# A change to a kernel

A Trainium2 kernel in raw Bass. Each change is traced through the code before it is run; then its result is given, and at the end why.

## The inputs

From the reference program:

~~~python
D_MODEL = 1024
BATCH = 1
SEQ = 256
DEPTH = 4
CHUNK = 64
N_MIXERS = 3
A_HEADS = 16
A_HEAD_DIM = D_MODEL // A_HEADS
A_LEFT_CHUNKS = 8
A_BAND = (A_LEFT_CHUNKS + 1) * CHUNK
A_REL_CLIP = 128
B_HEADS = 4
B_KEY_DIM = D_MODEL // 2
B_VAL_DIM = D_MODEL
B_HK = B_KEY_DIM // B_HEADS
B_HV = B_VAL_DIM // B_HEADS
B_GATE_RANK = 16
B_GATE_TAU = 16.0
C_HEADS = 8
C_HEAD_DIM = D_MODEL // (2 * C_HEADS)
C_Q_BLOCK = 128
T5_BUCKETS = 32
T5_MAX_DIST = 128
FFN_HIDDEN = ((8 * D_MODEL + 3 * 256 - 1) // (3 * 256)) * 256
DN_ALPHA = (2.0 * DEPTH) ** 0.25
DN_BETA = (8.0 * DEPTH) ** -0.25
N_A = (DEPTH + 2) // 3
N_B = (DEPTH + 1) // 3
N_C = DEPTH // 3
LN_EPS = 1e-5
RMS_EPS = 1e-6
DEPTH_2 = 1
N_MEM = 256
A_HEADS_2 = 8
A_HEAD_DIM_2 = 64
A_WIDTH = A_HEADS_2 * A_HEAD_DIM_2
IDX_HEADS = 8
IDX_DIM = 64
TOPK_MAX = 256
Q_BLOCK = 128
CONV_WIDTH = 512
CONV_K = 3
X_HEADS = 4
X_HEAD_DIM = D_MODEL // X_HEADS
D_FF = 2816
ROPE_THETA = 10000.0
EPS = 1e-6
_drawn_inputs = setup_inputs
def setup_inputs(seed=0):
    out = dict(first_inputs(seed))
    for name, value in second_inputs(seed + 1).items():
        if name != "x":
            out[name + "_2"] = value
    return out
def setup_inputs(seed=0):
    import zlib
    import numpy as np
    out = dict(_drawn_inputs(seed))
    spreads = {}
    factors = {'a_rel_bias': 4.552,
     'b_b_g': 3.72,
     'b_g_norm': 6.476,
     'c_lam_q2': 3.849,
     'c_lam_k2': 2.903,
     'c_g_norm': 7.308,
     'ffn2_pre_g_2': 2.928,
     'ffn2_post_g_2': 4.27}
    for name, (base, spread) in spreads.items():
        noise = np.random.default_rng([zlib.crc32(name.encode()), seed]).standard_normal(out[name].shape)
        drawn = base * np.exp(spread * noise) if base else spread * noise
        out[name] = __import__('jax').numpy.asarray(drawn.astype(out[name].dtype))
    for name, factor in factors.items():
        out[name] = (out[name] * factor).astype(out[name].dtype)
    return out
~~~

## The kernel

This version passes the check below. Parts that the changes do not touch are left out, as marked.

~~~python
import math
from contextlib import ExitStack
import numpy as np
import concourse.bass as bass
from concourse import mybir
F32 = mybir.dt.float32
F32R = mybir.dt.float32r
ALU = mybir.AluOpType
ACT = mybir.ActivationFunctionType
AX = mybir.AxisListType
P = 128
D = 1024
S = 256
NB = S // P
KD = D // P
CH = 64
# ... lines 17 to 29 left out
A_H = 16
C_H = 8
# ... lines 32 to 38 left out
HEADS = (0, 2, 1, 3)
# ... lines 40 to 43 left out
    def next(self, *events):
        self.count += self.step
        for event in events:
            if self.counting:
                assert event not in self.value, event
                self.value[event] = self.count
            assert self.value[event] == self.count, event
        return self.sem, self.step
    def at(self, event):
        return self.sem, (self.value.get(event, 1) if self.counting else self.value[event])
# ... lines 54 to 57 left out
        return self
    wait_ge = then_inc = matmul = transpose = activation = tensor_tensor = tensor_scalar = step
    scalar_tensor_tensor = tensor_copy = tensor_reduce = reduce_max = reduce_sum = reciprocal = step
    tensor_tensor_reduce = bn_stats = bn_aggr = max = match_replace = tensor_tensor_scan = memset = dma_start = step
# ... lines 62 to 67 stand in the diff
    with ExitStack() as ctx:
        def signal(name, step=1):
            s = Signal(ctx.enter_context(nc.semaphore(name)), step)
            signals.append(s)
# ... lines 72 to 75 left out
        psum_full = signal("psum_full")
        turned = signal("turned")
        w_hi_full = signal("w_hi_full")
        x_hi_full = signal("x_hi_full")
        act_step = signal("act_step")
        w_lo_full = signal("w_lo_full")
        x_lo_full = signal("x_lo_full")
        dve_step = signal("dve_step")
        pool_step = signal("pool_step")
# ... lines 85 to 103 left out
        xT = [sbuf("xT_hi", [P, KD, S], F32R), sbuf("xT_lo", [P, KD, S], F32R)]
        ident = sbuf("ident", [P, P])
# ... lines 106 to 111 left out
        bank = [ctx.enter_context(nc.psum_tensor(f"bank{i}", [P, 1024], F32)) for i in range(4)]
        def half(i):
            return bank[i // 2][:, 512 * (i % 2):512 * (i % 2) + 512]
        units, first = [], {}
        def unit(w, row0, rows, c0, cols):
            src = w[row0:row0 + rows, c0:c0 + cols].rearrange("(t p) c -> p t c", p=P)
            units.append((src, rows // P, cols))
        def units_cols(w, c0, n, rows=D):
            for c in range(n):
                unit(w, 0, rows, c0 + c * 256, 256)
        def units_rows(w, rows, c0=0):
# ... lines 123 to 134 left out
        for st in STAGES:
# ... lines 136 to 146 left out
            elif st == "c":
                units_qkv(ins["c_w_qkv"][0])
                units_rows(ins["c_w_o"][0], D)
            elif st[0] == "f":
                w = ins["ffn_w_gate_up"][int(st[1])]
                units_ffn(w, 0, w, FF, ins["ffn_w_down"][int(st[1])])
            elif st[0] == "g":
                n = f"ffn{st[1]}"
                units_ffn(ins[f"{n}_w1_2"][0], 0, ins[f"{n}_w3_2"][0], 0, ins[f"{n}_w2_2"][0])
            elif st == "d":
                w = ins["w_in_2"][0]
                units_rows(w, D, 0)
                unit(w, 0, D, 1024, 200)
# ... lines 160 to 167 stand in the diff
                units_cols(w, 0, 4)
                units_rows(w, D, D)
                units_cols(ins["xattn_w_q_2"][0], 0, 4)
                units_rows(ins["xattn_w_o_2"][0], D)
# ... lines 172 to 174 left out
        def unit_halves(n):
            _, tiles, cols = units[n]
            return slice(0, tiles // 2 * cols), slice(tiles // 2 * cols, tiles * cols)
# ... lines 178 to 202 left out
        class Gla:
            def __init__(self, scope):
                arr = lambda name, shape: sbuf(f"b_{name}", shape, scope=scope)
                self.qT, self.kT = arr("qT", [P, 4, S]), arr("kT", [P, 4, S])
                self.v, self.rs = arr("v", [P, NB, D]), arr("silu_r", [P, NB, D])
                self.z, self.la, self.t1 = arr("gate", [P, 4, S]), arr("log_a", [P, 4, S]), arr("tmp", [P, 4, S])
                self.keep = arr("keep", [P, S])
                self.dec = arr("decay", [P, 4, S // CH])
                self.kd = arr("k_dec", [P, NB, 4, P])
                self.state = arr("state", [P, 2, 4, 256])
                self.g1, self.g2, self.bg = arr("g1", [P, KD, 16]), arr("g2", [16, 512]), arr("bg", [P, 4])
                self.low = arr("low", [16, S])
                self.gn = arr("gn", [P, 256])
        class Dsa:
            def __init__(self, scope):
                arr = lambda name, shape, dt=F32: sbuf(f"d_{name}", shape, dt, scope)
# ... lines 219 to 225 stand in the diff
                self.aT = [arr(f"oT_{k}", [P, 4, S], F32R) for k in ("hi", "lo")]
                self.top8 = arr("top8", [P, 8])
                self.cw = arr("conv_w", [P, 4, 3])
                self.sig = arr("sig_ga", [P, KD, S])
                self.relu = self.soft.p[:, 1]
                flat = self.rope[:, :, :].rearrange("p b n -> p (b n)")
                self.gate_b = flat[:, 0:4 * S].rearrange("p (t n) -> p t n", n=S)
                self.gate_c = flat[:, 4 * S:4 * S + 4 * (S + 2)].rearrange("p (t n) -> p t n", n=S + 2)
                self.sigb = work[:, :, :].rearrange("p b d -> p (b d)").rearrange("p (t n) -> p t n", n=S)
        class Cross:
            def __init__(self, scope):
                arr = lambda name, shape, dt=F32: sbuf(f"x_{name}", shape, dt, scope)
# ... lines 238 to 241 left out
        at = {}
        mem_scope = ExitStack()
        for st in STAGES:
# ... lines 245 to 270 left out
        acc = [[half(2 * b + c) for c in range(2)] for b in range(NB)]
        closing = {}
        for st in STAGES:
# ... lines 274 to 283 left out
        before = dict(zip(STAGES, ("in", *STAGES[:-1])))
# ... lines 285 to 300 left out
        def with_fills(jobs, start, fills):
            left = list(start)
# ... lines 303 to 317 left out
        def tensor_program(e):
# ... lines 319 to 323 left out
                        e.wait_ge(*s.at(event))
                    emptied[k] = []
            def take(u, t):
                part = u, 2 * t // units[u][1]
# ... lines 328 to 345 stand in the diff
                    width = min(512, cols - 512 * c)
                    if width <= 0:
                        continue
                    for t in range(tiles):
                        if later and t == 4:
                            later()
                        take(u, t)
                        for i, (ai, wi) in enumerate(PASSES):
                            mm = e.matmul(psums[c][:, 0:width], x[ai][:, k0 + t, b * P:(b + 1) * P], w[wi][:, t, 512 * c:512 * c + width],
                                          start=opens and t == 0 and i == 0, stop=closes and t == tiles - 1 and i == 2)
                if events:
                    mm.then_inc(*psum_full.next(*events))
            def turn(src, key, banks, tiles, ready):
                for q in range(0, tiles, 4):
                    n = min(4, tiles - q)
                    bk = banks[(q // 4) % len(banks)]
# ... lines 362 to 364 left out
                    for j in range(n):
                        tr = e.transpose(half(bk)[:, j * P:(j + 1) * P], src[:, (q + j) * P:(q + j + 1) * P], ident[:, :])
                    tr.then_inc(*turned.next((key, q // 4)))
# ... lines 368 to 378 left out
            def x_ready(st, b, q):
                e.wait_ge(*x_lo_full.at(((before[st], b), q)))
            def ext_products(*keys):
                for key in keys:
                    bk = ext_bank[key]
                    e.wait_ge(*tables_full[key].at(key))
                    clear(bk)
                    if key == "c":
                        mm = e.matmul(half(bk)[0:C_H, :], tab_c, sel_c, start=True, stop=True)
                    else:
                        for k, n in enumerate((P, P, 1)):
                            mm = e.matmul(half(bk)[0:A_H, :], tab_a[int(key[1])][0:n, k, :], sel_a[0:n, k, :], start=k == 0, stop=k == 2)
                    mm.then_inc(*psum_full.next(("ext", key)))
                    emptied[bk] = [(dve_step, ("ext", key))]
            def opening(st, x, ready, second, evacuated):
                u0 = first[st] if st != "x" else first[st] + 4
                clear(0, 1)
                for s in range(4):
                    if s % 2 == 0:
                        ready(0, s // 2)
                    if s == 3:
                        second()
                    rows(u0 + s, x, 0, 2 * s, acc[0], s == 0, s == 3, [(st, "open", 0)] if s == 3 else [])
                clear(2, 3)
                for s in range(4):
                    if s % 2 == 0:
                        ready(1, s // 2)
                    rows(u0 + s, x, 1, 2 * s, acc[1], s == 0, s == 3, [("unit", u0 + s)] + [(st, "open", 1)] * (s == 3))
                for b in range(NB):
                    for c in range(2):
                        emptied[2 * b + c] = [(evacuated(c), (st, "v", b, c))]
            def close(st, x, ready, done=(), between=()):
                u0, total, base = closing[st]
                psums = [[half(base + 2 * b + c) for c in range(2)] for b in range(NB)]
                tail = tail_of(st)
                between = list(between)
                if not done:
                    clear(*range(base, base + 4))
                for s in range(total):
                    if s not in tail and (s, 1) not in done:
                        for b in range(NB):
                            ready(s, b)
                            rows(u0 + s, x, b, 2 * s, psums[b], s == 0, False, [("unit", u0 + s)] if b else [])
                left = [[s for s in tail if (s, b) not in done] for b in range(NB)]
                for c in range(2):
                    for s in left[0]:
                        ready(s, 0)
                        rows(u0 + s, x, 0, 2 * s, psums[0], s == 0, s == total - 1, [(st, "acc", 0, c)] if s == left[0][-1] else [], [c])
                for c in range(2):
                    for s in left[1]:
                        if between:
                            between.pop(0)()
                        if c == 1 and s == left[1][-1]:
                            if st != STAGES[-1]:
                                hand_on(st, 0)
                        ready(s, 1)
                        rows(u0 + s, x, 1, 2 * s, psums[1], s == 0, s == total - 1,
                             [("unit", u0 + s)] * c + [(st, "acc", 1, c)] * (s == left[1][-1]), [c])
                for b in range(NB):
                    for c in range(2):
                        emptied[base + 2 * b + c] = [(dve_step, (st, "freed", b, c))]
            def ffn(st):
                f, u0 = at[st], first[st]
                for b in range(NB):
                    x_ready(st, b, 0)
                    clear(2 * b, 2 * b + 1)
                    for k in range(4):
                        ps = half(2 * b + k % 2)[:, 256 * (k // 2):256 * (k // 2) + 256]
                        names = [("unit", u0 + k)] if b else []
# ... lines 448 to 464 left out
                def ready(s, b):
                    if s < 2:
                        e.wait_ge(*x_lo_full.at(((st, "late", 1), 0)))
                    else:
                        e.wait_ge(*x_lo_full.at((st, "h", s)))
                close(st, f.hT, ready)
            def turn_p(st, n, slots, blocks):
                soft = at[st].soft
                e.wait_ge(*dve_step.at((st, "p", n)))
                for kb in range(blocks):
                    clear(6 + kb)
                    for i in range(slots):
                        tr = e.transpose(half(6 + kb)[:, i * P:(i + 1) * P], soft.p[:, n % 2, i, kb * P:(kb + 1) * P], ident[:, :])
                    tr.then_inc(*turned.next((st, "p", n, kb)))
                    emptied[6 + kb] = [(act_step, (st, "pT", n, kb))]
            def heads_to_rows(st, n, b, values_of):
                ps = half(6)[:, 0:2 * P].rearrange("p (t n) -> p t n", n=P)
                for sl in range(4):
                    pos = slice(64 * (HEADS[sl] % 2), 64 * (HEADS[sl] % 2) + 64)
                    for kb in range(b + 1):
                        mm = e.matmul(ps[pos, HEADS[sl] // 2, :], values_of(kb, HEADS[sl]), at[st].soft.pT[:, n % 2, kb, sl, :],
# ... lines 486 to 548 left out
            def mixer_b():
# ... lines 550 to 583 left out
                for b in range(NB):
                    clear(4 + b)
                    for h in range(4):
                        tr = e.transpose(half(4 + b)[:, h * P:(h + 1) * P], m.kT[:, h, b * P:(b + 1) * P], ident[:, :])
                    tr.then_inc(*turned.next((st, "kd", b)))
                    emptied[4 + b] = [(act_step, (st, "kd", b))]
                def chunk_kv(n):
# ... lines 591 to 596 left out
                    for h in range(4):
                        mm = e.matmul(bank[2 + n % 2][:, 256 * h:256 * h + 256], m.kd[at_rows, b, h, :], m.v[at_rows, b, 256 * h:256 * h + 256],
# ... lines 599 to 601 left out
                def readout(n):
# ... lines 603 to 608 left out
                    for h in range(4):
                        mm = e.matmul(bank[b][at_rows, 256 * h:256 * h + 256], m.qT[:, h, n * CH:(n + 1) * CH], m.state[:, n % 2, h, :],
                                      start=True, stop=True)
                    mm.then_inc(*psum_full.next((st, "read", n)))
# ... lines 613 to 625 left out
                def ready(s, b):
                    e.wait_ge(*x_lo_full.at(((st, "o", b), 1)))
                close(st, xT, ready)
            def mixer_d():
# ... lines 630 to 635 left out
                def step(i):
                    c = i // 2
                    half_F(u0 + 5 + c, i % 2, xT, 0, c % 4)
                    if i % 2:
                        emptied[c % 4] = [(dve_step if c in (10, 11) else act_step, (st, "F", c))]
                def to_features(b):
                    e.wait_ge(*dve_step.at((st, "rope", b)))
                    for k, c0 in enumerate((0, 640)):
                        clear(4 + k)
                        for t in range(4):
# ... lines 646 to 655 stand in the diff
                to_features(0)
                step(4)
                step(5)
                to_features(1)
                e.wait_ge(*act_step.at((st, "k", 1, 1)))
                i = 6
                for b in range(NB):
                    nk = P * (b + 1)
                    for g in range(2):
                        clear(4, 5)
                        for sl in range(4):
                            h = 4 * g + HEADS[sl]
                            pos = slice(64 * (h % 2), 64 * (h % 2) + 64)
                            mm = e.matmul(half(4 + sl // 2)[:, 256 * (sl % 2):256 * (sl % 2) + nk], m.qiT[pos, h // 2, b * P:(b + 1) * P], m.kiT[pos, 0:nk],
                                          start=True, stop=True)
                        mm.then_inc(*psum_full.next((st, "index", b, g)))
# ... lines 672 to 676 left out
                for what, n in order_d:
# ... lines 678 to 682 left out
                    if what == "score":
                        clear(4, 5)
                        for sl in range(4):
                            h = 4 * g + HEADS[sl]
                            pos = slice(64 * (h % 2), 64 * (h % 2) + 64)
                            mm = e.matmul(half(4 + sl // 2)[:, 256 * (sl % 2):256 * (sl % 2) + nk], m.qaT[pos, h // 2, b * P:(b + 1) * P], m.kaT[pos, 0:nk],
                                          start=True, stop=True)
                        mm.then_inc(*psum_full.next((st, "score", n)))
# ... lines 691 to 693 left out
                    elif what == "values":
                        clear(6)
                        e.wait_ge(*act_step.at((st, "pT", n, b)))
                        heads_to_rows(st, n, b, lambda kb, h: m.proj[:, kb, 576:640])
# ... lines 698 to 715 stand in the diff
                uo = closing[st][0]
                e.wait_ge(*x_lo_full.at((("mem", 1, 4), 0)))
                for c in range(4):
                    for i in range(2):
                        half_F(u0 + c, i, m.mT, 0, c)
# ... lines 721 to 725 left out
                for what, n in order_x:
# ... lines 727 to 731 left out
                    if what == "out":
                        s, b = n
                        e.wait_ge(*x_lo_full.at((st, "o", 2 * (s // 2) + b)))
# ... lines 735 to 739 left out
                    if what == "score":
                        e.wait_ge(*act_step.at((st, "q", 2 * g + 1)))
                        clear(4)
                        for q in range(2):
                            for k in range(2):
                                mm = e.matmul(half(4)[:, 256 * q:256 * q + 256], m.qT[:, 4 * g + 2 * q + k, b * P:(b + 1) * P], m.kT[:, 4 * g + 2 * q + k, :],
                                              start=k == 0, stop=k == 1)
                        mm.then_inc(*psum_full.next((st, "score", n)))
# ... lines 748 to 750 left out
                    elif what == "values":
# ... lines 752 to 755 left out
                        for q in range(2):
                            for d in range(2):
                                for kb in range(2):
                                    c0 = 256 * (2 * g + q) + d * P
                                    mm = e.matmul(half(5)[:, (2 * q + d) * P:(2 * q + d + 1) * P], m.v[:, kb, c0:c0 + P], m.soft.pT[:, n % 2, kb, q, :],
# ... lines 761 to 763 left out
                def ready(s, b):
# ... lines 765 to 779 left out
        def scalar_program(e):
            split = [0]
            def hi_to(n):
                while split[0] <= min(n, len(units) - 1):
                    u = split[0]
                    if u >= SPLIT_SLOTS:
                        e.wait_ge(*psum_full.at(("unit", u - SPLIT_SLOTS)))
                    e.wait_ge(*raw_full[u % RAW_SLOTS].at(u))
                    for k, sl in enumerate(unit_halves(u)):
                        e.activation(w_hi[u % SPLIT_SLOTS][:, sl], raw[u % RAW_SLOTS][:, sl], ACT.Copy).then_inc(*w_hi_full.next((u, k)))
                    split[0] += 1
# ... lines 791 to 822 left out
            def close(st, between=()):
                u0, total, _ = closing[st]
                tail = tail_of(st)
                for s in range(total):
                    if s not in tail and st not in began:
                        hi_to(u0 + s + 4)
                gather(st, 0, 0)
                gather(st, 0, 1)
                finish(st, 0)
                for step in between:
                    step()
                gather(st, 1, 0)
                if st != STAGES[-1]:
                    hand_on(st, 0)
                last = u0 + total + 3
                hi_to(last - len(tail) + 1)
                gather(st, 1, 1)
                hi_to(last - len(tail) + 2)
                finish(st, 1)
                hi_to(last)
# ... lines 843 to 942 left out
            def mixer_b():
# ... lines 944 to 980 left out
                for b in range(NB):
                    e.wait_ge(*turned.at((st, "kd", b)))
                    e.activation(m.kd[:, b, :, :], half(4 + b).rearrange("p (h n) -> p h n", n=P), ACT.Copy).then_inc(*act_step.next((st, "kd", b)))
# ... lines 984 to 994 left out
            def mixer_d():
                st, m, u0 = "d", at["d"], first["d"]
                hand_on(before[st], 1)
                def evacuate(b):
                    e.wait_ge(*psum_full.at((st, "open", b)))
                    for c in range(2):
                        e.activation(m.proj[:, b, 512 * c:512 * c + 512], acc[b][c], ACT.Copy).then_inc(*act_step.next((st, "v", b, c)))
                opening_units(st, evacuate)
                hi_to(u0 + 8)
                for b in range(NB):
                    e.wait_ge(*psum_full.at((st, "rest", b)))
                    e.activation(m.proj[:, b, 1024:1224], half(4 + b)[:, 0:200], ACT.Copy).then_inc(*act_step.next((st, "rest", b)))
                def step(i):
# ... lines 1008 to 1010 left out
                    ps = half(c % 4).rearrange("p (m n) -> p m n", n=S)
                    if c not in (10, 11):
                        e.wait_ge(*psum_full.at(("unit", u0 + 5 + c)))
                        q = c % 4
                        if c < 8:
                            a = e.activation((m.sig, m.sigb)[c // 4][:, 2 * q:2 * q + 2, :], ps, ACT.Sigmoid)
                        elif c < 10:
                            a = e.activation(m.gate_c[:, 2 * (c - 8):2 * (c - 8) + 2, 2:S + 2], ps, ACT.Copy)
                        else:
                            a = e.activation(m.gate_b[:, 2 * (c - 12):2 * (c - 12) + 2, :], ps, ACT.Copy)
# ... lines 1021 to 1031 stand in the diff
                    for k, dst in enumerate((m.kaT, m.kiT)):
                        e.wait_ge(*turned.at((st, "k", b, k)))
                        e.activation(dst[:, b * P:(b + 1) * P], half(6 + k)[:, 0:P], ACT.Copy).then_inc(*act_step.next((st, "k", b, k)))
                for i in range(4):
                    step(i)
# ... lines 1037 to 1060 left out
                for what, n in order_d:
# ... lines 1062 to 1065 left out
                    if what == "score":
                        exps(st, n, 4, P * (b + 1))
                    elif what == "turn":
                        copy_pT(st, n, 4, b + 1)
                    elif what == "values":
# ... lines 1071 to 1084 stand in the diff
                close(st, [lambda b=b, t0=t0: mem_turned(b, t0) for b in range(NB) for t0 in (0, 4)])
            def mixer_x():
                st, m, u0 = "x", at["x"], first["x"]
                uo = closing[st][0]
                for c in range(4):
                    e.wait_ge(*psum_full.at(("unit", u0 + c)))
                    e.activation(m.kT[:, 2 * c:2 * c + 2, :], half(c).rearrange("p (m n) -> p m n", n=S), ACT.Copy).then_inc(*act_step.next((st, "k", c)))
                    hi_to(u0 + c + 4)
                hand_on("d", 1)
                opening_units(st, lambda b: None)
                for what, n in order_x:
                    if what == "F":
                        if n % 2:
                            c = n // 2
                            e.wait_ge(*psum_full.at(("unit", u0 + 8 + c)))
                            e.activation(m.qT[:, 2 * c:2 * c + 2, :], half(c % 4).rearrange("p (m n) -> p m n", n=S), ACT.Copy).then_inc(*act_step.next((st, "q", c)))
# ... lines 1101 to 1114 left out
            e.dma_start(sel_c, ins["c_sel_t5"]).then_inc(*tables_full["c"].next())
            e.dma_start(tab_c, ins["t5_table"]).then_inc(*tables_full["c"].next("c"))
# ... lines 1117 to 1136 left out
        def vector_program(e):
            split = [0]
            def own():
                e.wait_ge(*dve_step.last())
            def lo_to(n):
                while split[0] <= min(n, len(units) - 1):
                    u = split[0]
                    for k, sl in enumerate(unit_halves(u)):
                        h, l = w_hi[u % SPLIT_SLOTS][:, sl], w_lo[u % SPLIT_SLOTS][:, sl]
                        e.wait_ge(*w_hi_full.at((u, k)))
                        e.tensor_tensor(l, raw[u % RAW_SLOTS][:, sl], h.bitcast(F32), ALU.subtract).then_inc(*w_lo_full.next((u, k)))
                    split[0] += 1
            def lower(lo, src, hi, event):
                e.wait_ge(*x_hi_full.at(event))
                e.tensor_tensor(lo, src, hi.bitcast(F32), ALU.subtract).then_inc(*x_lo_full.next(event))
            def turned_lo(dst, block, key, tiles, t0, banks, gain=None):
                for q in range(0, tiles, 4):
                    n = min(4, tiles - q)
                    ps = half(banks[(q // 4) % len(banks)])[:, 0:n * P].rearrange("p (t n) -> p t n", n=P)
                    hi = dst[0][:, t0 + q:t0 + q + n, block * P:(block + 1) * P]
                    lo = dst[1][:, t0 + q:t0 + q + n, block * P:(block + 1) * P]
# ... lines 1158 to 1244 left out
            def close(st, between=()):
                u0, total, _ = closing[st]
                tail = tail_of(st)
                for s in range(total):
                    if s not in tail and st not in began:
                        lo_to(u0 + s + 4)
                gather(st, 0, 0)
                gather(st, 0, 1)
                finish(st, 0)
                for step in between:
                    step()
                gather(st, 1, 0)
                if st != STAGES[-1]:
                    hand_on(st, 0)
                last = u0 + total + 3
                lo_to(last - len(tail) + 1)
                gather(st, 1, 1)
                lo_to(last - len(tail) + 2)
                finish(st, 1)
                lo_to(last)
# ... lines 1265 to 1452 left out
            def mixer_d():
# ... lines 1454 to 1512 left out
                for b in range(NB):
# ... lines 1514 to 1516 left out
                    for g in range(2):
                        e.wait_ge(*act_step.at((st, "relu", b, g)))
                        for sl in range(4):
                            wv = m.proj[:, b, 1216 + 4 * g + HEADS[sl]:1217 + 4 * g + HEADS[sl]]
                            own()
                            e.scalar_tensor_tensor(sc[:, 0:nk], m.relu[:, sl, 0:nk], wv, sc[:, 0:nk], op0=ALU.mult,
                                                   op1=ALU.add).then_inc(*dve_step.next(*([(st, "index", b, g)] if sl == 3 else [])))
# ... lines 1524 to 1546 left out
                e.wait_ge(*pool_step.at((st, "pad")))
                zc = m.qiT
                for k in range(4):
                    own()
                    e.tensor_scalar(zc[:, k, :], m.gate_c[:, k, 0:S], m.cw[:, k, 0:1], None, ALU.mult).then_inc(*dve_step.next())
                    for j in (1, 2):
                        own()
                        e.scalar_tensor_tensor(zc[:, k, :], m.gate_c[:, k, j:j + S], m.cw[:, k, j:j + 1], zc[:, k, :],
                                               op0=ALU.mult, op1=ALU.add).then_inc(*dve_step.next())
                own()
                e.wait_ge(*act_step.at((st, "F", 13)))
                e.tensor_tensor(zc[:, :, :], zc[:, :, :], m.gate_b[:, :, :], ALU.mult).then_inc(*dve_step.next((st, "conv")))
# ... lines 1559 to 1580 stand in the diff
                close(st, [lambda b=b, t0=t0: mem_turned(b, t0) for b in range(NB) for t0 in (0, 4)])
            def mixer_x():
                st, m, u0 = "x", at["x"], first["x"]
                uo = closing[st][0]
                lo_to(u0 + 7)
                hand_on("d", 1)
                def evacuate(b):
                    e.wait_ge(*psum_full.at((st, "open", b)))
                    for c in range(2):
                        e.tensor_copy(m.v[:, b, 512 * c:512 * c + 512], acc[b][c]).then_inc(*dve_step.next((st, "v", b, c)))
                opening_units(st, evacuate)
                for what, n in order_x:
# ... lines 1593 to 1602 left out
                    if what == "score":
                        if n == 0:
                            e.wait_ge(*pool_step.at((st, "none")))
# ... lines 1606 to 1628 left out
        def pool_program(e):
# ... lines 1630 to 1637 left out
            def ext_store(*keys):
                for key in keys:
                    e.wait_ge(*dve_step.at(("ext", key)))
                    e.dma_start(ext_dram[key], ext[key]).then_inc(*ext_full[key].next(key))
            def mask_bias(st):
                for b in range(NB):
                    c0 = b * P + P * (b + 1) - CH
                    e.wait_ge(*bias_full.at(st))
                    e.wait_ge(*pool_step.last())
                    ms = e.memset(at[st].bias[P - CH:P, :, c0:c0 + CH], MASKED)
                    ms.then_inc(*pool_step.next(*([(st, "bias")] * b)))
            e.memset(minus_half[:, :], -0.5).then_inc(*pool_step.next("half"))
            e.wait_ge(*pool_step.at("half"))
            for st in STAGES:
# ... lines 1652 to 1658 left out
                if st == "b":
                    keep = at[st].keep
                    e.wait_ge(*psum_full.at((before[st], "acc", 1, 1)))
                    e.wait_ge(*pool_step.last())
                    e.memset(keep[:, :], 1.0).then_inc(*pool_step.next())
                    e.wait_ge(*pool_step.last())
                    e.memset(keep[:, :].rearrange("p (n c) -> p n c", c=CH)[:, :, 0:1], 0.0).then_inc(*pool_step.next((st, "keep")))
                    for b in range(NB):
                        rsqrt(stats[:, b, 0:4], (st, "o mean", b), (st, "o rsqrt", b))
                if st == "x":
                    e.wait_ge(*psum_full.at((before[st], "acc", 1, 1)))
                    e.wait_ge(*pool_step.last())
                    e.memset(at[st].none[:, :], 0.0).then_inc(*pool_step.next((st, "none")))
                if st == "d":
                    m = at[st]
                    e.wait_ge(*act_step.at((st, "q", 1, 1)))
                    e.wait_ge(*act_step.at((st, "k", 1, 1)))
                    e.wait_ge(*pool_step.last())
# ... lines 1677 to 1682 stand in the diff
            loaded = [0]
            def loads_to(n):
                while loaded[0] <= min(n, len(units) - 1):
                    u = loaded[0]
# ... lines 1687 to 1691 left out
            def gains(st):
                prev = before[st]
                if st == "a0":
                    for key in ("a0", "a1", "c"):
                        e.wait_ge(*ext_full[key].at(key))
                if st in layer_norms:
# ... lines 1698 to 1700 left out
                    e.dma_start(gain_g[:, :], broadcast_row(ins[f"{name}_g"][i], D)).then_inc(*gain_g_full.next(st))
                    if prev != "in":
                        e.wait_ge(*dve_step.at((prev, "out", 1, 1)))
                    e.dma_start(gain_b[:, :], broadcast_row(ins[f"{name}_b"][i], D)).then_inc(*gain_b_full.next(st))
                else:
                    e.wait_ge(*dve_step.at((prev, "centred" if prev in layer_norms else "gained", 1, 1)))
                    e.dma_start(gain_g[:, :], broadcast_row(ins[post_norms[st][0]][0], D)).then_inc(*gain_g_full.next(st))
                    if st in pre_norms:
                        e.wait_ge(*dve_step.at((prev, "out" if prev in layer_norms else "pre", 1, 1)))
                        e.dma_start(gain_b[:, :], broadcast_row(ins[pre_norms[st]][0], D)).then_inc(*gain_b_full.next(st))
            def bias(st):
                key = st
# ... lines 1713 to 1715 left out
                e.wait_ge(*ext_full[key].at(key))
                for b in range(NB):
                    nk = P * (b + 1)
                    for n, (head, slot, dims) in enumerate(groups):
                        src = bass.AP(tensor=ext_dram[key].tensor, offset=head * REL + S - b * P - P, ap=[[1, P], dims, [1, nk]])
                        done = [st] if b == 1 and n == len(groups) - 1 else []
                        e.dma_start(at[st].bias[:, slot:slot + heads, b * P:b * P + nk], src).then_inc(*bias_full.next(*done))
            e.dma_start(ident[:, :], ins["c_ident"]).then_inc(*ident_full.next(0))
# ... lines 1724 to 1803 left out
    ins = {n: nc.dram_tensor(n, a.shape, mybir.dt.from_np(a.dtype), kind="ExternalInput").ap() for n, a in arrays.items()}
# ... lines 1805 to 1808 left out
~~~

## The check

Each version is built for the chip and then run in the instruction-level simulator with its race detector on. The run must end, and the outputs must be finite and agree with the reference within bounds. A version can fail by a data race, a semaphore race, a deadlock, NaN or inf, wrong values, a read of memory that it has not written, or a refusal by the build. The simulator fills memory that was never written with NaN and refuses most reads of bytes that still belong to an earlier tile.

## Change 1, to the kernel above

~~~diff
--- before.py
+++ after.py
@@ -62,6 +62,8 @@
 def reversed_block(ap):
     step, n = ap.ap[-1]
     return bass.AP(tensor=ap.tensor, offset=ap.offset + step * (n - 1), ap=[*ap.ap[:-1], [-step, n]])
+def twice(ap):
+    return bass.AP(tensor=ap.tensor, offset=ap.offset, ap=[ap.ap[0], [0, 2], *ap.ap[1:]])
 def broadcast_row(row, width):
     return bass.AP(tensor=row.tensor, offset=row.offset, ap=[[0, P], [1, width]])
 def build_program(nc, ins, out):
@@ -160,8 +162,9 @@
                 units_cols(w, 2760, 8)
                 units_cols(w, 1736, 4)
                 units_cols(w, 1224, 2)
-                units_cols(ins["w_a_out_2"][0], 0, 4, 512)
-                units_cols(ins["w_b_out_2"][0], 0, 4, 512)
+                for name in ("w_a_out_2", "w_b_out_2"):
+                    for c0 in (0, 512):
+                        unit(ins[name][0], 0, 512, c0, 512)
                 units_rows(ins["w_out_2"][0], D)
             else:
                 w = ins["xattn_w_kv_2"][0]
@@ -219,7 +222,6 @@
                 self.proj, self.rope = arr("proj", [P, NB, 1224]), arr("rope", [P, NB, 1216])
                 self.cs, self.causal = arr("cos_sin", [P, NB, 64]), arr("causal", [P, NB, S])
                 self.qaT, self.qiT = arr("qaT", [P, 4, S]), arr("qiT", [P, 4, S])
-                self.kk = arr("kk", [P, NB, 2 * P])
                 self.kaT, self.kiT = arr("kaT", [P, S]), arr("kiT", [P, S])
                 self.score, self.left, self.mask = arr("score", [P, NB, S]), arr("left", [P, S]), arr("mask", [P, NB, S])
                 self.soft = Soft("d", scope)
@@ -328,18 +330,20 @@
                 if part not in split_seen:
                     split_seen.add(part)
                     e.wait_ge(*w_lo_full.at(part))
-            def half_F(u, m, x, k0, bk):
+            def half_F(u, m, x, k0, bk, *events):
                 w, (_, tiles, cols) = parts(u), units[u]
-                if m == 0:
+                if m % 2 == 0:
                     clear(bk)
                 ps = half(bk).rearrange("p (m n) -> p m n", n=S)
                 for t in range(tiles):
                     take(u, t)
                     for i, (wi, ai) in enumerate(PASSES):
-                        mm = e.matmul(ps[:, m, :], w[wi][:, t, m * P:(m + 1) * P], x[ai][:, k0 + t, :],
+                        mm = e.matmul(ps[:, m % 2, :], w[wi][:, t, m * P:(m + 1) * P], x[ai][:, k0 + t, :],
                                       start=t == 0 and i == 0, stop=t == tiles - 1 and i == 2)
                 if m == cols // P - 1:
-                    mm.then_inc(*psum_full.next(("unit", u)))
+                    events += (("unit", u),)
+                if events:
+                    mm.then_inc(*psum_full.next(*events))
             def rows(u, x, b, k0, psums, opens, closes, events, halves=(0, 1), later=None):
                 w, (_, tiles, cols) = parts(u), units[u]
                 for c in halves:
@@ -646,10 +650,10 @@
                             tr = e.transpose(half(4 + k)[:, t * P:(t + 1) * P], m.rope[:, b, c0 + t * P:c0 + (t + 1) * P], ident[:, :])
                         tr.then_inc(*turned.next((st, "q", b, k)))
                         emptied[4 + k] = [(act_step, (st, "q", b, k))]
-                    e.wait_ge(*act_step.at((st, "kk", b)))
-                    for k in range(2):
+                    for k, c0 in enumerate((512, 1152)):
                         clear(6 + k)
-                        e.transpose(half(6 + k)[:, 0:P], m.kk[:, b, k * P:(k + 1) * P], ident[:, :]).then_inc(*turned.next((st, "k", b, k)))
+                        key = twice(m.rope[:, b, c0:c0 + 64])
+                        e.transpose(half(6 + k)[:, 0:P], key, ident[:, :]).then_inc(*turned.next((st, "k", b, k)))
                         emptied[6 + k] = [(act_step, (st, "k", b, k))]
                 for i in range(4):
                     step(i)
@@ -698,18 +702,18 @@
                 e.wait_ge(*x_lo_full.at((st, "o", 3)))
                 for c in range(4):
                     for i in range(2):
-                        half_F(u0 + 19 + c, i, m.aT, 0, c)
+                        half_F(u0 + 19 + c // 2, 2 * (c % 2) + i, m.aT, 0, c, *[(st, "a", c)] * i)
                     emptied[c] = [(dve_step, (st, "ya", c))]
                 e.wait_ge(*x_lo_full.at((st, "conv")))
                 for c in range(4):
                     for i in range(2):
-                        half_F(u0 + 23 + c, i, xT, 4, c)
+                        half_F(u0 + 21 + c // 2, 2 * (c % 2) + i, xT, 4, c, *[(st, "b", c)] * i)
                     emptied[c] = [(dve_step, (st, "yb", c))]
                 x = at["x"]
                 def mem_turn(b, t0):
                     turn(mem[:, b, t0 * P:(t0 + 4) * P], ("mem", b, t0), (2 * b + t0 // 4,), 4, [[(dve_step, ("mem", b))]])
                 def ready(s, b):
-                    e.wait_ge(*x_lo_full.at((st, "merged", min(s, 2))))
+                    e.wait_ge(*x_lo_full.at((st, "merged", s)))
                 close(st, xT, ready, between=[lambda b=b, t0=t0: mem_turn(b, t0) for b in range(NB) for t0 in (0, 4)])
             def mixer_x():
                 st, m, u0 = "x", at["x"], first["x"]
@@ -1021,11 +1025,6 @@
                         a.then_inc(*act_step.next((st, "F", c)))
                     hi_to(u0 + 9 + c)
                 def to_features(b):
-                    e.wait_ge(*dve_step.at((st, "rope", b)))
-                    for k, c0 in enumerate((512, 1152)):
-                        for q in range(2):
-                            a = e.activation(m.kk[:, b, k * P + 64 * q:k * P + 64 * q + 64], m.rope[:, b, c0:c0 + 64], ACT.Copy)
-                    a.then_inc(*act_step.next((st, "kk", b)))
                     for k, dst in enumerate((m.qaT, m.qiT)):
                         e.wait_ge(*turned.at((st, "q", b, k)))
                         e.activation(dst[:, :, b * P:(b + 1) * P], half(4 + k).rearrange("p (t n) -> p t n", n=P), ACT.Copy).then_inc(*act_step.next((st, "q", b, k)))
@@ -1071,14 +1070,13 @@
                         values_hi(st, n, m.aT[0][:, 2 * g:2 * g + 2, b * P:(b + 1) * P], half(6)[:, 0:2 * P].rearrange("p (t n) -> p t n", n=P))
                 e.wait_ge(*dve_step.at((st, "conv")))
                 e.activation(xT[0][:, 4:8, :], m.qiT[:, :, :], ACT.Copy).then_inc(*x_hi_full.next((st, "conv")))
-                for c in range(8):
-                    hi_to(u0 + 23 + c)
-                    if c in (4, 5, 7):
-                        k = c - 4
-                        for q in ((k,) if k < 2 else (2, 3)):
-                            e.wait_ge(*dve_step.at((st, "y", q)))
-                            a = e.activation(xT[0][:, 2 * q:2 * q + 2, :], m.sigb[:, 2 * q:2 * q + 2, :], ACT.Copy)
-                        a.then_inc(*x_hi_full.next((st, "merged", min(k, 2))))
+                hi_to(u0 + 24)
+                for c in range(4):
+                    sl = slice(2 * c, 2 * c + 2)
+                    e.wait_ge(*pool_step.at((st, "y", c)))
+                    e.activation(xT[0][:, sl, :], m.sigb[:, sl, :], ACT.Copy).then_inc(*x_hi_full.next((st, "merged", c)))
+                    if c % 2:
+                        hi_to(u0 + 25 + c // 2)
                 gain = pre_gain["mem_g_2"]
                 def mem_turned(b, t0):
                     turned_hi(at["x"].mT, b, ("mem", b, t0), 4, t0, (2 * b + t0 // 4,), gain[:, t0:t0 + 4])
@@ -1559,22 +1557,22 @@
                 lower(xT[1][:, 4:8, :], zc[:, :, :], xT[0][:, 4:8, :], (st, "conv"))
                 for c in range(4):
                     dst = m.sig[:, 2 * c:2 * c + 2, :]
-                    e.wait_ge(*psum_full.at(("unit", u0 + 19 + c)))
+                    e.wait_ge(*psum_full.at((st, "a", c)))
                     e.tensor_tensor(dst, dst, half(c).rearrange("p (m n) -> p m n", n=S), ALU.mult).then_inc(*dve_step.next((st, "ya", c)))
-                    lo_to(u0 + 23 + c)
+                    if c % 2:
+                        lo_to(u0 + 23 + c // 2)
+                def merged_lo(c):
+                    sl = slice(2 * c, 2 * c + 2)
+                    lower(xT[1][:, sl, :], m.sigb[:, sl, :], xT[0][:, sl, :], (st, "merged", c))
                 for c in range(4):
                     dst = m.sigb[:, 2 * c:2 * c + 2, :]
-                    e.wait_ge(*psum_full.at(("unit", u0 + 23 + c)))
+                    e.wait_ge(*psum_full.at((st, "b", c)))
                     e.tensor_tensor(dst, dst, half(c).rearrange("p (m n) -> p m n", n=S), ALU.mult).then_inc(*dve_step.next((st, "yb", c)))
-                    own()
-                    e.tensor_tensor(dst, dst, m.sig[:, 2 * c:2 * c + 2, :], ALU.add).then_inc(*dve_step.next((st, "y", c)))
-                    if c != 2:
-                        e.wait_ge(*x_hi_full.at((st, "merged", min(c, 2))))
-                        for q in ((c,) if c < 2 else (2, 3)):
-                            sl = slice(2 * q, 2 * q + 2)
-                            d = e.tensor_tensor(xT[1][:, sl, :], m.sigb[:, sl, :], xT[0][:, sl, :].bitcast(F32), ALU.subtract)
-                        d.then_inc(*x_lo_full.next((st, "merged", min(c, 2))))
-                    lo_to(u0 + 27 + c)
+                    if c:
+                        merged_lo(c - 1)
+                    if c % 2:
+                        lo_to(u0 + 25 + c // 2)
+                merged_lo(3)
                 gain = pre_gain["mem_g_2"]
                 def mem_turned(b, t0):
                     turned_lo(at["x"].mT, b, ("mem", b, t0), 4, t0, (2 * b + t0 // 4,), gain[:, t0:t0 + 4])
@@ -1677,6 +1675,10 @@
                     e.memset(m.gate_c[:, :, 0:2], 0.0).then_inc(*pool_step.next((st, "pad")))
                     for b in range(NB):
                         rsqrt(stats[:, b, 16:17], ("mem mean", b), ("mem rsqrt", b))
+                    for c in range(4):
+                        dst = m.sigb[:, 2 * c:2 * c + 2, :]
+                        e.wait_ge(*dve_step.at((st, "yb", c)))
+                        e.tensor_tensor(dst, dst, m.sig[:, 2 * c:2 * c + 2, :], ALU.add).then_inc(*pool_step.next((st, "y", c)))
                 for b in range(NB):
                     norm(st, b)
         def sync_program(e):
~~~

### Trace

1. The diff, in order.
- `twice`: a stride-0 view, shape [P, 2, 64].
- Units: `w_a_out_2` and `w_b_out_2` go from eight units of 512x256 to four of 512x512.
- `kk` is dropped from SBUF.
- `half_F`: takes extra events; the bank half is `m % 2`, the weight column `m * P`.
- PE `to_features`: transposes `rope` directly through `twice`; the `kk` wait goes.
- PE mixer_d tail: units u0+19..22, events ("a", c) and ("b", c), `ready` waits on "merged" s.
- ACT `to_features`: the `kk` copies and their `rope` wait go.
- ACT tail: `hi_to(u0 + 24)`, four merged copies into `xT[0]`, a `hi_to` after each odd c.
- DVE tail: the add and event "y" leave; `merged_lo(c)` is delayed by one c.
- Pool: the four adds into `sigb` arrive, on `pool_step`.

2. Unit numbers. Stage d has 4 row units (u0..3), one rest unit (u0+4), then 8 + 4 + 2 column units (u0+5..18). The a units are now u0+19, 20, the b units u0+21, 22, and `w_out_2` is u0+23..26. A unit holds 4 tiles x 512 = 2048 elements per partition, as does 8 x 256, so slot size is unchanged. `unit_halves` cuts at 1024 and `take` gives part 0 for t = 0, 1 and part 1 for t = 2, 3; these agree. The lines that set `closing` are left out.

3. `half_F` by hand. For c = 0: u0+19, m = 0, 1, bank 0, event ("a", 0) at m = 1. For c = 1: u0+19, m = 2, 3, bank 1; m = 2 clears bank 1, and m = 3 emits ("a", 1) with ("unit", u0+19). For c = 3: u0+20, m = 2, 3, bank 3. `*[(st, "a", c)] * i` is empty at i = 0. Columns reach 512. A 256-column caller still emits its unit at m = 1 and gets no extra event. No event is named twice.

4. Key transpose. Does anyone still produce what PE reads? `rope` is written by DVE, and PE waits at the top: `e.wait_ge(*dve_step.at((st, "rope", b)))`. The view puts 64 features in columns 0:64 and again in 64:128, which is what the four `kk` copies made. The partition dimension comes first and the repeat is a free step, so the SBUF rule on partitions from dim 0 holds. Whether the builder takes a three-dimensional input with a two-dimensional output is not shown; the Trainium skill does not say. ACT loses a `rope` wait, but its remaining reads there are of PSUM behind `turned`.

5. Weight slots and deadlock. The pairing of `hi_to(u0 + 9 + c)` with unit u0+5+c points to four split slots. After step c = 13, ACT is at u0+22. `hi_to(u0 + 24)` waits for units u0+19 and u0+20. These need aT and weights already split, and banks 2 and 3 are freed from the F and then the ya events, none of which needs ACT's later work. DVE's `lo_to(u0 + 23)` after ya 1 needs only unit u0+19. For the b part: DVE yb 1, then `merged_lo(0)` waits for ACT merged 0, which waits for Pool y 0 after yb 0. `lo_to(u0 + 25)` waits for ACT's `hi_to(u0 + 25)`, which follows merged 1 and Pool y 1, and yb 1 is already issued. At c = 3, yb 3 is issued before `merged_lo(2)`. No cycle appears.

6. Pool's adds. They read `m.sig` and `sigb`, both in SBUF, so GpSimd can serve them. The wait on ("yb", c) is later on `dve_step` than ("ya", c), so both products are covered. `merged_lo(c)` waits for the x_hi event that ACT posts after the Pool wait, so DVE sees the sum. Pool's adds sit after the `mem mean` rsqrts, whose producers are left out.

7. Overwriting `xT`. Tiles 0..3 were the input of the F units. ACT's earlier `hi_to(u0 + 22)` waits for unit u0+18, the last F reader, so merged 0 and merged 1, into tiles 0:4, are safe. Tiles 4:8 differ: `xT[0][:, 4:8, :]` holds the conv result, and the b products read it with `half_F(u0 + 21 + c // 2, 2 * (c % 2) + i, xT, 4, c, ...)`, k0 = 4, t = 0..3. Every c, including c = 3, reads tiles 4, 5, 6 and 7.

8. When does ACT write tiles 4:6? At c = 2: `e.wait_ge(*pool_step.at((st, "y", c)))`, then `e.activation(xT[0][:, sl, :], ...)` with sl = 4:6. Pool y 2 waits for ("yb", 2), and DVE's yb 2 waits for ("b", 2), which is the last matmul of unit u0+22 at m = 1. PE then runs c = 3, m = 2 and 3 of unit u0+22, still reading `xT[0][:, 4:6, :]`.

9. Might another wait cover it? The `hi_to(u0 + 25)` after c = 1 waits for unit u0+21, which is c = 0 and 1 only. `hi_to(u0 + 26)`, which waits for unit u0+22, comes after c = 3. DVE's work before yb 2 is ya, yb 0, yb 1, `merged_lo(0)` and `lo_to(u0 + 25)`; none waits for b 3. Pool waits only for yb. PE's c = 3 does not wait for ACT merged 2 either: it clears bank 3, freed by ya 3 long before. So nothing orders the write with those reads in either direction. The removed code copied q = 2 and q = 3 together at c = 7, after ("y", 3), and so after unit b 3; that ordering went with the block.

10. The neighbouring writes. Merged 3 into tiles 6:8 waits for y 3, after ("b", 3), and is safe. On DVE, `merged_lo(2)` into `xT[1]` tiles 4:6 is issued at c = 3 after `psum_full.at((st, "b", c))`, so the low part is ordered. Only the high write of tiles 4:6 is loose. `ready` waits on merged s for all four pairs, which matches the closing reads.

11. Weighing. The builder's view of the stride-0 transpose and the left-out `closing` lines stay unsettled, with nothing printed against them. The write of `xT[0]` tiles 4:6 against the PE reads of b, c = 3 lacks any semaphore path on every schedule. Wrong values could also follow, but a race detector should report the unordered pair first. The forecast is a data race.

Verdict before the run: it fails with a data race (chance of passing: 5 in 100).

### Result

The version was refused by the build.

~~~text
AssertionError: matmul: the stationary operand (lhsT) lowers to [[2432, 128], [0, 2], [1, 64]], which must be a [K, M] pattern with exactly one free dimension (got 3 dims including the partition dim); slice or rearrange lhsT so its free dims merge (the compiler back end: "RHS AP can only have one free dimension")
  line 1770, in build_program: block.tensor(tensor_program)
  line 779, in tensor_program: mixer_d()
  line 660, in mixer_d: to_features(0)
  line 656, in to_features: e.transpose(half(6 + k)[:, 0:P], key, ident[:, :]).then_inc(*turned.next((st, "k", b, k)))
~~~

## Trying a fix

The build refuses the key transpose: `in_` is the stationary operand, and `twice(m.rope[:, b, c0:c0 + 64])` lowers to [[2432, 128], [0, 2], [1, 64]]. Step 0 and step 1 cannot merge, while one free dimension is required. The change's `key = twice(...)` replaced contiguous `kk`. A repair must put the 64 features on both partition halves without `kk`: two plain 64-column transposes into partitions 0:64 and 64:128, signalled by the last, as `heads_to_rows` places its halves. Undoing `kk`'s removal would cost the aim. Step 8's hidden race also needs ACT to wait for ("b", 3) before writing `xT[0]` tiles 4:6. Pool's adds also lack the `pool_step.last()` wait that the printed Pool memsets have.

~~~diff
--- before.py
+++ after.py
@@ -63,6 +63,4 @@
     step, n = ap.ap[-1]
     return bass.AP(tensor=ap.tensor, offset=ap.offset + step * (n - 1), ap=[*ap.ap[:-1], [-step, n]])
-def twice(ap):
-    return bass.AP(tensor=ap.tensor, offset=ap.offset, ap=[ap.ap[0], [0, 2], *ap.ap[1:]])
 def broadcast_row(row, width):
     return bass.AP(tensor=row.tensor, offset=row.offset, ap=[[0, P], [1, width]])
@@ -653,6 +651,7 @@
                     for k, c0 in enumerate((512, 1152)):
                         clear(6 + k)
-                        key = twice(m.rope[:, b, c0:c0 + 64])
-                        e.transpose(half(6 + k)[:, 0:P], key, ident[:, :]).then_inc(*turned.next((st, "k", b, k)))
+                        for q in range(2):
+                            tr = e.transpose(half(6 + k)[64 * q:64 * q + 64, 0:P], m.rope[:, b, c0:c0 + 64], ident[:, :])
+                        tr.then_inc(*turned.next((st, "k", b, k)))
                         emptied[6 + k] = [(act_step, (st, "k", b, k))]
                 for i in range(4):
@@ -1074,4 +1073,6 @@
                 for c in range(4):
                     sl = slice(2 * c, 2 * c + 2)
+                    if c == 2:
+                        e.wait_ge(*psum_full.at((st, "b", 3)))
                     e.wait_ge(*pool_step.at((st, "y", c)))
                     e.activation(xT[0][:, sl, :], m.sigb[:, sl, :], ACT.Copy).then_inc(*x_hi_full.next((st, "merged", c)))
@@ -1679,4 +1680,5 @@
                         dst = m.sigb[:, 2 * c:2 * c + 2, :]
                         e.wait_ge(*dve_step.at((st, "yb", c)))
+                        e.wait_ge(*pool_step.last())
                         e.tensor_tensor(dst, dst, m.sig[:, 2 * c:2 * c + 2, :], ALU.add).then_inc(*pool_step.next((st, "y", c)))
                 for b in range(NB):
~~~

Each transpose now has one free dimension of 64 and fills its own partition half; the later one carries the event ACT awaits. Unit u0+22 is split and bank 3 freed by ya 3 before ACT waits for ("b", 3), so that wait should close the race without a cycle. Pool's extra wait counts only its own past. Remaining risks are the builder's view of a transpose output starting at partition 64 and the left-out `closing` lines. A pass is likely. Chance of passing: 84 in 100.

The patched version was refused by the build.

~~~text
DOES NOT COMPILE: (Matmult: I-11695)Source Kernel "kernel:"File "kernel.py",line 654 [INTERNAL_ERROR] [NCC_IBIR151] PSUM partition on transpose matrix multiplication outputs must be 0, got partition 64 instead!
[cut]
~~~

### A second try, on top of the first

The run shows that the first fault is gone: the stationary operand with step 0 is no longer named. The first patch fell short, because the build gives NCC_IBIR151 at line 654: a transpose output must start at PSUM partition 0, and it got 64. That 64 is `64 * q` at q = 1 in `half(6 + k)[64 * q:64 * q + 64, 0:P]`. The rest of the message is cut. A repair must fill partitions 64:128 by another instruction, still without `kk`. An ordinary matmul with the 64 `rope` columns stationary and `ident` moving gives `rope.T @ ident`, the same turned block. `heads_to_rows` already writes matmul outputs at partitions 64:128, so that placement builds. Using `matmul` for both halves keeps them alike. The two waits added before stay.

~~~diff
--- before.py
+++ after.py
@@ -652,5 +652,5 @@
                         clear(6 + k)
                         for q in range(2):
-                            tr = e.transpose(half(6 + k)[64 * q:64 * q + 64, 0:P], m.rope[:, b, c0:c0 + 64], ident[:, :])
+                            tr = e.matmul(half(6 + k)[64 * q:64 * q + 64, 0:P], m.rope[:, b, c0:c0 + 64], ident[:, :], start=True, stop=True)
                         tr.then_inc(*turned.next((st, "k", b, k)))
                         emptied[6 + k] = [(act_step, (st, "k", b, k))]
~~~

The rule named in the message concerns transpose outputs; a plain fp32 matmul with K = 128, M = 64 and 128 moving columns has the shape class of `heads_to_rows`. Its two `start=True` writes clear different quadrants, so neither harms the other, and the last one still signals `turned`. Products with the identity should keep the keys to fp32 accuracy, though the top-k choice is sensitive to rounding. The left-out `closing` lines remain the other risk. A pass is likely. Chance of passing: 85 in 100.

The patched version passed the check.

The pass confirms that the patch cures the refusal; the patched version was not run on a chip. `kk` stays out, but each key now takes two matmuls in place of one transpose. No run tested either added wait alone. The ("b", 3) wait holds merged 2 behind b 3, which the overwrite of `xT[0]` tiles 4:6 needs; copying it after y 3 would also serve. That unit u0+22 is fully split by then rests, for its low half, on DVE's `lo_to(u0 + 9 + c)` at step c = 13. Pool's wait may be more order than needed. The first try said that the printed Pool memsets have such a wait; `e.memset(minus_half[:, :], -0.5)` has none.

## Why change 1 failed

The deciding rule is the builder's, stated in its message: the stationary operand has exactly one free dimension. It reaches the new call because a transpose computes `in.T @ identity` (the Trainium skill's TensorE page), so `key` is that operand. Before the change, four ACT copies per block laid each of the two keys out twice in `kk`, and `m.kk[:, b, k * P:(k + 1) * P]` is one contiguous run.

On a chip. The build refuses this version, so no program exists and nothing reaches a chip.

The trace in hindsight. Step 4 went wrong. It noted "a three-dimensional input with a two-dimensional output", called acceptance "not shown", and moved on. It tested the partition rule only, and never asked which matmul operand the input becomes. The other stationary operands printed, such as `w[wi][:, t, m * P:(m + 1) * P]`, have one free dimension. That was a warning; the rule itself comes from the message.

Step 11 put the race first although a build refusal precedes any run.

Step 9 also misread the removed code. Its loop over q = 2 and 3 waits for ("y", q) before each copy, so the copy of q = 2 came after ("y", 2) only. With the four split slots of step 5, what put that copy after unit b 3, then u0+26, was the `hi_to(u0 + 23 + c)` in front of it at c = 7. The step's finding about the new code does not depend on this.

Steps 7 to 9 trace a second fault that the printed lines support: nothing shown orders the merged 2 write to `xT[0]` tiles 4:6 with the b products of c = 3. The build stopped before any run could report it. The patched version orders the write with a wait on ("b", 3), and no run was made without that wait, so the race is read from the code and not shown by a result.

To carry over. When a change hands a new access pattern to a TensorE transpose or matmul, write out its [step, count] pairs and check that the stationary operand, which is a transpose's input, merges to one free dimension. A stride-0 repeat in front of a contiguous run does not merge. Check the output too: the build takes an fp32 transpose's output only from PSUM partition 0, while a plain fp32 matmul with M = 64 may start at partition 64.
